# A change to a kernel

A Trainium2 kernel in raw Bass. Each change is traced through the code before it is run; then its result is given, and at the end why.

## The inputs

From the reference program:

~~~python
D_MODEL = 1024
BATCH = 1
SEQ = 128
DEPTH = 2
DEC_BATCH = 1
DEC_SEQ = 256
PAST_LEN = 128
GRID_W = 64
EPS = 1e-6
NEG_INF = -1e30
N_HEADS = 8
N_KV_HEADS = 2
GQA_GROUP = N_HEADS // N_KV_HEADS
HEAD_DIM = 64
ATTN_WIDTH = N_HEADS * HEAD_DIM
KV_WIDTH = N_KV_HEADS * HEAD_DIM
WINDOW = 128
BLOCK = 128
ROPE_THETA = 10000.0
SSD_HEADS = 8
SSD_HEADDIM = 64
SSD_WIDTH = SSD_HEADS * SSD_HEADDIM
SSD_GROUPS = 2
D_STATE = 64
BC_WIDTH = SSD_GROUPS * D_STATE
D_CONV = 5
CHUNK = 128
XBC_WIDTH = SSD_WIDTH + 2 * BC_WIDTH
MIX_WIDTH = ATTN_WIDTH + SSD_WIDTH
IN_WIDTH = ATTN_WIDTH + 2 * KV_WIDTH + XBC_WIDTH + SSD_WIDTH + 2 * SSD_HEADS
N_EXPERTS = 16
N_EXPERT_GROUPS = 4
EXPERTS_PER_GROUP = N_EXPERTS // N_EXPERT_GROUPS
TOP_K = 2
D_FF = 256
kernel_name = 'hybrid_diffusion_ssd_swa_moe_step'
~~~

The reference program's inputs, by name, type and shape:

~~~text
x_prompt: float32 [1, 128, 1024]
x_sample: float32 [1, 256, 1024]
cache_k: float32 [1, 2, 128, 2, 64]
cache_v: float32 [1, 2, 128, 2, 64]
state_ssm: float32 [1, 2, 2, 8, 64, 64]
c: float32 [1, 1024]
c_ctx: float32 [1024]
norm1_w: float32 [2, 1024]
norm2_w: float32 [2, 1024]
final_norm_w: float32 [1024]
w_ada: float32 [2, 1024, 6144]
b_ada: float32 [2, 6144]
w_in: float32 [2, 1024, 2064]
conv_w: float32 [2, 5, 768]
conv_b: float32 [2, 768]
attn_sink: float32 [2, 8]
dt_bias: float32 [2, 2, 8]
a_log: float32 [2, 2, 8]
d_skip: float32 [2, 8]
ssd_norm_w: float32 [2, 512]
w_out: float32 [2, 1024, 1024]
w_router: float32 [1024, 16]
router_bias: float32 [16]
w_gate: float32 [2, 16, 1024, 256]
w_up: float32 [2, 16, 1024, 256]
w_down: float32 [2, 16, 256, 1024]
~~~

## The kernel

This version passes the check below. Parts that the changes do not touch are left out, as marked.

~~~python
import concourse.bass as bass
from concourse import mybir
from contextlib import ExitStack
import numpy as np
P = 128
DM = 1024
KT = DM // P
DEPTH = 2
NT = 3
H = 8
HD = 64
KVH = 2
# ... lines 13 to 21 left out
E = 16
F = 256
CAP = 128
HALF = CAP // 2
FIXED = 4
# ... lines 27 to 31 left out
ADA_U, IN_U, OUT_U, MOE_U = 12, 4, 2, 24
# ... lines 33 to 52 left out
NB = len(BLOCKS)
# ... lines 54 to 62 left out
NEG = -1e30
SCALE = HD ** -0.5
def hybrid_step(nc, x_prompt, x_sample, cache_k, cache_v, state_ssm, c, c_ctx, norm1_w, norm2_w,
# ... lines 66 to 68 left out
    fp32, bf16, i32, u32 = mybir.dt.float32, mybir.dt.bfloat16, mybir.dt.int32, mybir.dt.uint32
# ... lines 70 to 73 left out
    with ctx:
        def sb(name, *shape):
            return ctx.enter_context(nc.sbuf_tensor(name, [P, *shape], fp32))
        def sem(name):
            return ctx.enter_context(nc.semaphore(name))
        ring = sb("ring", SLOTS, UNIT)
        x = sb("x", NT, DM)
        xn = sb("xn", NT, DM)
        mixed = xn
        acc = xn
        hT = sb("hT", KT, NT * P)
# ... lines 85 to 92 left out
        gate_at = ((xpad[:, 0:DM], xpad[:, DM:2 * DM]),
                   (xpad[:, 2 * DM:3 * DM], conv[:, :, :].rearrange("p m w -> p (m w)")[:, DM:2 * DM]))
        scT = conv[:, :, :].rearrange("p m w -> p (m w)")[:, 0:3 * 512].rearrange("p (n c) -> p n c", n=3)
        xs_tok = sb("xs_tok", NT, 512)
# ... lines 97 to 102 left out
        kz = xs_tok[:, :, :].rearrange("p t c -> p (t c)")[:, 0:2 * 4 * P].rearrange("p (a k c) -> p a k c", a=2, k=4)
        work = sb("work", 4, 512)
        xg = [ssd[:, i * DM:(i + 1) * DM] for i in range(3)] + [
            rot[:, :, :].rearrange("p a c -> p (a c)")[:, 0:DM]]
        xgT = work[:, :, :].rearrange("p (b a) c -> p b (a c)", b=2)
        fnw = xgT[:, 1, :]
        sil, hid, hidT = (xs_tok[:, i, :].rearrange("p (b c) -> p b c", b=2) for i in range(3))
        y_rows = qkv[:, :, :].rearrange("p t c -> p (t c)")[:, 0:2 * DM].rearrange("p (b c) -> p b c", b=2)
        onehot = conv[:, :, :].rearrange("p m w -> p (m w)")[:, 0:4 * NT * P // 2].bitcast(bf16).rearrange(
            "p (b t c) -> p b t c", b=4, t=NT)
        ident = sb("ident", P)
# ... lines 114 to 119 left out
        tok_id = ctx.enter_context(nc.sbuf_tensor("tok_id", [P, NT, 2], bf16))
        e_row = sb("e_row", E)
        idx = ctx.enter_context(nc.sbuf_tensor("idx", [P, E], u32))
        y_idx = ctx.enter_context(nc.sbuf_tensor("y_idx", [P, 2, NT], u32))
        rounds = ctx.enter_context(nc.sbuf_tensor("rounds", [P, DEPTH], i32))
        gw = sb("gw", 2, NT)
        wt = sb("wt", 2, NT)
# ... lines 127 to 136 left out
        modT = sb("modT", DEPTH, 48, 2)
        amod = sb("amod", 2 * DEPTH, KT, 2)
        wr = sb("wr", KT, E)
# ... lines 140 to 149 left out
        ss = sb("ss", 5, NT)
        rstd = sb("rstd", 5, NT)
# ... lines 152 to 171 left out
        ranks = qT[:, 2, :, :].rearrange("p a c -> p (a c)")
        count, count_key, rank = ranks[:, 0:E], ranks[:, 16:16 + E], ranks[:, 32:32 + RANKED]
        cap_row, base_row = ranks[:, 48:48 + E], ranks[:, 64:64 + E]
# ... lines 175 to 183 stand in the diff
        s_rows, s_x, s_small, s_state = sem("rows_landed"), sem("x_landed"), sem("small_landed"), sem("state_landed")
        s_snw, s_fnw = sem("snw_landed"), sem("fnw_landed")
        s_const = sem("consts_made")
        s_pool, s_dve = sem("pool_step"), sem("dve_step")
        s_zero, s_ctxs, s_order = sem("borders_zeroed"), sem("ctx_state_copied"), sem("expert_order_made")
        s_prmT, s_prm, s_cT, s_a = sem("prm_transposed"), sem("prm_copied"), sem("c_silu"), sem("a_made")
        s_ada, s_row, s_rowT, s_mod = (sem(n) for n in (
            "ada_mm", "ada_rows_copied", "ada_transposed", "mod_made"))
        s_ss, s_rstd, s_xn, s_tr, s_hA, s_hD = (sem(n) for n in (
# ... lines 193 to 206 left out
        s_sto, s_stoc, s_yoff, s_cdec, s_seg, s_dexp, s_scm, s_y = (sem(n) for n in (
            "state_out_transposed", "state_out_copied", "yoff_mm", "decay_rows", "seg_made", "decay_exp",
            "decay_scores", "y_mm"))
        s_brows = sem("bada_rows_landed")
        s_yv, s_gss, s_grs, s_ssd = (sem(n) for n in (
            "y_skip_made", "gated_sumsq", "gated_rstd", "ssd_done"))
        s_gt, s_gtc, s_gst = sem("gate_transposed"), sem("gate_cols_copied"), sem("gate_rows_stored")
        s_gate = [sem(f"gates_landed{w}") for w in range(2)]
# ... lines 215 to 221 stand in the diff
            "slot_tokens_made", "result_rows_made"))
        s_bt, s_btc, s_h = sem("h_transposed_back"), sem("h_rows_copied"), sem("h_rows_stored")
        gathered = [sem(f"gathered{i}") for i in range(4)]
        s_tx, s_xgc, s_gu, s_sil, s_hid, s_th, s_htc, s_dn, s_yc = (sem(n) for n in (
            "xg_transposed", "xgT_copied", "gate_up_mm", "silu_done", "hid_made", "hid_transposed",
            "hidT_copied", "down_mm", "y_copied"))
        y_stored = [sem(f"y_stored{i}") for i in range(2)]
        combined = [sem(f"results_gathered{i}") for i in range(NT)]
        RESULT_STEPS = 11
        s_rounds, o_pass, o_step, o_rows, o_add, o_c, o_pos, o_sel, o_c0 = (sem(n) for n in (
            "rounds_counted", "over_passed", "over_step", "over_rows", "over_added", "over_results", "over_positions", "over_column", "over_ids_copied"))
        o_oh, o_idm, o_idx, o_w, o_g, o_tx, o_xgc, o_gu, o_sil, o_hid, o_th, o_htc, o_dn, o_yc, o_yst = (
# ... lines 234 to 236 left out
        s_y_out, s_yst, s_out = sem("final_made"), sem("y_stored"), sem("stored")
        def slot(u):
            return ring[:, u % SLOTS, :].rearrange("p (k n) -> p k n", k=KT)
# ... lines 240 to 249 left out
        def grp(t):
            return min(t, 1)
# ... lines 252 to 254 left out
        router_psum = bank[7][:, 128:128 + NT * E]
        exp_rows = work[0:E, 0, 0:NT * P]
        PV_BANK = (5, 6, 5)
        ADA_BANK = 7
# ... lines 259 to 264 stand in the diff
        F0, F1, F2, F3, F4 = 100, 450, 550, 650, 1000
        rows = lambda w: w.rearrange("l (k p) -> (l k) p", p=P)
        by_row = lambda w: w.rearrange("(p k) f -> p (k f)", k=KT)
        done_rounds = {}
        def overflow(eng, l, step, start=None, stop=None, end=None):
# ... lines 270 to 285 left out
        def _(sp):
            def used(u):
                kind, n = ORDER[u]
                if kind == "ada":
                    return s_ada, n + 1
                if kind == "in":
# ... lines 292 to 298 stand in the diff
            def load(s, parts):
                for dst, src in parts:
                    sp.dma_start(dst, src).then_inc(landed[s], 16)
            def columns(u, w):
                v = w.rearrange("(k p) n -> p k n", p=P)
                if u >= SLOTS:
                    sp.wait_ge(*used(u - SLOTS))
# ... lines 306 to 322 left out
            for l in range(DEPTH):
# ... lines 324 to 343 left out
                sp.wait_ge(s_dn, NB * (l + 1))
                def again(e, q):
                    sp.wait_ge(o_dn, q + 1)
# ... lines 347 to 349 left out
                    sp.dma_start(ring[:, OVER_DN, 0:2 * DM].rearrange("p (f n) -> p f n", f=2),
                                 w_down[l, e].rearrange("(f p) n -> p f n", p=P)).then_inc(o_w, 16)
                def all_used(steps):
# ... lines 353 to 358 stand in the diff
                sp.dma_start(dst, xn[:, t, :]).then_inc(s_yst, 16)
            sp.wait_ge(s_yst, 16 * NT)
            sp.wait_ge(s_out, 16 * STORES * DEPTH)
        @block.gpsimd
        def _(pool):
            n = [0]
            def step(ins):
                n[0] += 1
                ins.then_inc(s_pool, 1)
                pool.wait_ge(s_pool, n[0])
# ... lines 369 to 400 left out
            for l in range(DEPTH):
# ... lines 402 to 453 left out
                for b in range(NB):
                    pool.wait_ge(s_idx, 2 * l + (1 if b < FIXED else 2))
                    if NB * l + b >= 4:
                        pool.wait_ge(s_tx, NB * l + b - 3)
                    pool.indirect_dma_start(
                        out=xg[b % 4], out_offset=None, in_=h_rows[:, :],
# ... lines 460 to 489 stand in the diff
            dma = act.dma_start
            act.sem_inc(s_yc, 2)
            for b in range(2):
                act.sem_inc(y_stored[b], 16)
            for dst, src in (
# ... lines 495 to 497 left out
                dma(dst, src).then_inc(s_rows, 16)
# ... lines 499 to 519 left out
            for dst, src in small:
                dma(dst, src).then_inc(s_small, 16)
# ... lines 522 to 549 stand in the diff
                act.wait_ge(s_gt, l + 1)
                act.activation(gate_cols[:, 0:n, :],
                               bank[ADA_BANK][0:2 * KT, 0:n * P].rearrange("r (n c) -> r n c", n=n),
                               ACT.Copy).then_inc(s_gtc, 1)
                act.wait_ge(s_gtc, l + 1)
                for g in range(2):
                    dma(gate_dram[k:k + n, g].rearrange("n b c -> b n c"), gate_cols[g::2, 0:n, :]).then_inc(s_gst, 16)
# ... lines 557 to 559 left out
                for w in range(2):
                    for g in range(2):
# ... lines 562 to 571 stand in the diff
                for t in range(NT):
                    act.wait_ge(s_q, NT * l + t + 1)
                    act.activation(qkv[:, t, 0:AW].rearrange("p (j a d) -> p a j d", a=2, d=HD),
                                   bank[t][:, :].rearrange("p (a j d) -> p a j d", a=2, d=HD),
                                   ACT.Copy).then_inc(s_qc, 1)
# ... lines 577 to 606 left out
                for t in range(NT):
                    nk = P if t == 0 else 3 * P
                    act.wait_ge(s_nm, NT * l + t + 1)
                    for h in range(H):
                        act.activation(probs[:, h, 0:nk], probs[:, h, 0:nk], ACT.Exp, scale=SCALE,
                                       bias=nm[:, t, h:h + 1], accum_out=rs[:, t, h:h + 1]).then_inc(s_exp, 1)
# ... lines 613 to 615 left out
                for i in range(4):
                    act.wait_ge(s_xtr, 5 * l + i + 1)
                    dst = xs_tok[:, i, :] if i < NT else b_tok[:, :, :].rearrange("p t c -> p (t c)")
# ... lines 619 to 644 left out
                for k in range(12):
# ... lines 646 to 648 left out
                    act.activation(work[:, k % 2, :], work[:, k % 2, :], ACT.Exp, scale=-1.0).then_inc(s_dexp, 1)
                    if k == 8:
                        ada_rows(l + 1)
                gates(l)
# ... lines 653 to 667 stand in the diff
                def silu(e, b):
                    act.wait_ge(s_gu, e + (NB * l + 1))
                    act.activation(sil[:, b, :], bank[b][:, 0:F], ACT.Silu).then_inc(s_sil, 1)
                def store(e, b, turn):
                    act.wait_ge(s_dn, e + (NB * l + 1))
                    act.wait_ge(y_stored[b], 16 * turn + (16 * (NB // 2) * l + 16))
                    for hf in range(2):
                        act.activation(y_rows[:, b, hf * 512:(hf + 1) * 512], bank[5 + hf][:, :],
                                       ACT.Copy).then_inc(s_yc, 1)
# ... lines 677 to 684 left out
                silu(NB - 1, 1)
                if l == DEPTH - 1:
# ... lines 687 to 699 stand in the diff
                    act.wait_ge(o_gu, q + 1)
                    act.activation(sil[:, 0, :], bank[0][:, 0:F], ACT.Silu).then_inc(o_sil, 1)
                    act.wait_ge(o_dn, q + 2)
                    for hf in range(2):
# ... lines 704 to 713 stand in the diff
            def step(ins):
                n[0] += 1
                ins.then_inc(s_dve, 1)
                dve.wait_ge(s_dve, n[0])
            dve.sem_inc(o_add, 1)
# ... lines 719 to 733 left out
            def modulation(i):
# ... lines 735 to 743 left out
                ins.then_inc(s_mod, 1)
                dve.wait_ge(s_mod, i + 1)
                if i == 0:
                    dve.wait_ge(s_prm, 1)
                for k in range(2 * DEPTH):
                    l, w = k // 2, k % 2
                    if a < 48 * l + 24 * w + 16 <= b:
                        dve.scalar_tensor_tensor(
# ... lines 752 to 776 stand in the diff
                for t in range(NT):
# ... lines 778 to 786 left out
                for m in range(XM):
                    dve.wait_ge(s_xbcc, XM * l + m + 1)
                    tap = lambda k: prm[:, 48 + 30 * l + 6 * k + m:49 + 30 * l + 6 * k + m]
                    bias = prm[:, 108 + 6 * l + m:109 + 6 * l + m]
# ... lines 791 to 813 left out
                def masked(t, h):
# ... lines 815 to 817 left out
                    dve.tensor_tensor_reduce(out=probs[:, h, 0:nk], in0=bank[(8 * t + h) % 3][:, 0:nk],
                                             in1=amask[:, m0:m0 + nk // P, :].rearrange("p a b -> p (a b)"),
                                             scale=1.0, scalar=2 * NEG, op0=ALU.add, op1=ALU.max,
# ... lines 821 to 877 left out
                def finish(t):
# ... lines 879 to 895 left out
                    for g in range(2):
                        zg = z[:, g * 256:(g + 1) * 256]
                        ins = dve.tensor_tensor_reduce(out=work[:, 2, g * 256:(g + 1) * 256], in0=zg, in1=zg, scale=1.0,
                                                       scalar=0.0, op0=ALU.mult, op1=ALU.add,
                                                       accum_out=gss[:, t, g:g + 1])
# ... lines 901 to 915 left out
                for kt in sorted(set(range(KT)) - set(MIX_ACT)):
# ... lines 917 to 932 stand in the diff
                dve.wait_ge(s_ret, l + 1)
                step(dve.tensor_scalar(R(0), router_psum, 1.0, None, ALU.add))
                step(dve.reciprocal(R(0), R(0)))
# ... lines 936 to 962 left out
                dve.tensor_tensor(R(5), R(3), R(2), ALU.add).then_inc(s_sel, 1)
# ... lines 964 to 967 left out
                                         op0=ALU.mult, op1=ALU.add)
# ... lines 969 to 975 stand in the diff
                    dve.tensor_tensor(onehot[:, e, :, :], rep(slots_f[:, :], NT), bc(rt[:, 1, :, e], CAP),
# ... lines 977 to 991 left out
                for b in range(FIXED, NB):
                    p, part = BLOCKS[b]
                    dve.wait_ge(s_idm, NB * l + b - 3)
                    w = CAP // len(part)
                    for i, k in enumerate(part):
                        last = dve.tensor_tensor(onehot[:, b % 4, :, i * w:(i + 1) * w], rep(slots_f[:, 0:w], NT),
# ... lines 998 to 1004 stand in the diff
                    step(dve.tensor_tensor(E3(R(6)), E3(R(1)), rep(base_row, NT), ALU.add))
                    for i, chosen in enumerate((3, 2)):
                        step(dve.tensor_tensor(R(5), R(chosen), R(0), ALU.mult))
                        dve.tensor_reduce(R(4)[:, 12 + 4 * i:12 + 4 * i + NT].unsqueeze(2), rt[:, 5, :, :],
                                          AX.X, ALU.add)
# ... lines 1010 to 1017 stand in the diff
                    dve.tensor_reduce(gw[:, 0, :].unsqueeze(2), rt[:, 6, :, :], AX.X, ALU.add)
                    step(dve.tensor_tensor(R(7), R(2), R(0), ALU.mult))
# ... lines 1020 to 1032 left out
                    for k in range(1, MORE):
                        step(dve.tensor_scalar(R(4)[:, 10:11], top, float(k * CAP), None, ALU.is_gt))
# ... lines 1035 to 1041 stand in the diff
                    for hf in range(2):
                        dve.tensor_copy(xgT[:, b, hf * 512:(hf + 1) * 512], bank[3 + hf][:, :]).then_inc(s_xgc, 1)
# ... lines 1044 to 1070 left out
                def again(e, q):
# ... lines 1072 to 1076 left out
                    dve.tensor_copy(R(4)[:, 16:17], bank[7][:, 64:65]).then_inc(o_c0, 1)
                    dve.wait_ge(o_c0, q + 1)
                    dve.tensor_tensor(idx[:, 0:1], R(4)[:, 16:17], bank[7][:, 65:66], ALU.add).then_inc(o_idx, 1)
                    dve.wait_ge(o_tx, q + 1)
                    dve.tensor_copy(xgT[:, 0, 0:512], bank[3][:, :])
                    dve.tensor_copy(xgT[:, 0, 512:1024], bank[4][:, :]).then_inc(o_xgc, 1)
                    dve.wait_ge(o_sil, q + 1)
                    dve.tensor_tensor(hid[:, 0, :], sil[:, 0, :], bank[0][:, F:2 * F], ALU.mult).then_inc(o_hid, 1)
# ... lines 1085 to 1125 stand in the diff
            pe.sem_inc(o_dn, 1)
            def arrived(u):
                pe.wait_ge(landed[u % SLOTS], 32 * (u // SLOTS + 1))
            pe.wait_ge(s_const, 1)
            pe.wait_ge(s_rows, 16 * 6)
            tr(bank[0][:, 0:120], prm_rows[0:120, :], ident[0:120, 0:120]).then_inc(s_prmT, 1)
# ... lines 1132 to 1149 left out
            def ada_columns(i):
                n = 2 * (ADA_CUT[i] - (0, *ADA_CUT)[i])
                pe.wait_ge(s_row, i + 1)
                for blk in range(ADA_BLK):
# ... lines 1154 to 1170 stand in the diff
                    last = tr(bank[ADA_BANK][0:2 * KT, k * P:(k + 1) * P],
                              modT[:, ll, 24 * w + 16:24 * w + 24, :].rearrange("p b g -> p (b g)"), ident[:, :])
# ... lines 1173 to 1175 left out
            tr(bank[1][:, 0:96], bada_rows[0:96, :], ident[0:96, 0:96]).then_inc(s_prmT, 1)
            ada(ADA_CUT[0])
            pe.wait_ge(s_iota, 2)
# ... lines 1179 to 1188 stand in the diff
                arrived(u + 1)
                if l == 0:
# ... lines 1191 to 1224 left out
                for t in range(NT):
# ... lines 1226 to 1231 left out
                    src = qkv[:, 0, 0:512] if t == 0 else rot[:, t - 1, 0:512]
# ... lines 1233 to 1382 left out
                for kt in range(KT):
# ... lines 1384 to 1387 left out
                    for t in range(NT):
                        last = tr(bank[MIX_BANK[kt]][:, t * P:(t + 1) * P], mixed[:, t, kt * P:(kt + 1) * P],
                                  ident[:, :])
# ... lines 1391 to 1418 stand in the diff
                mm(pos[:, E:2 * E], ones_b, chosen_b[:, 0, :], start=False, stop=False)
                for a in range(NT - 1):
                    last = mm(pos[:, 2 * E:3 * E], ones_b, chosen_b[:, a, :], start=False, stop=a == NT - 2)
                for a in range(NT):
                    last = mm(bank[7][:, 96:96 + E], ones_b, chosen_b[:, a, :], start=a == 0, stop=a == NT - 1)
# ... lines 1424 to 1430 stand in the diff
                    pe.wait_ge(s_oh, NB * l + e + 1)
                    slot_tokens(e % 4, e, s_idm)
# ... lines 1433 to 1538 left out
~~~

## The check

Each version is built for the chip and then run in the instruction-level simulator with its race detector on. The run must end, and the outputs must be finite and agree with the reference within bounds. A version can fail by a data race, a semaphore race, a deadlock, NaN or inf, wrong values, a read of memory that it has not written, or a refusal by the build. The simulator fills memory that was never written with NaN and refuses most reads of bytes that still belong to an earlier tile.

## Change 1, to the kernel above

~~~diff
--- before.py
+++ after.py
@@ -175,9 +175,12 @@
         order = ranks[:, 96:96 + RANKED].bitcast(i32)
         perm = ranks[:, 112:112 + RANKED * RANKED].rearrange("p (r e) -> p r e", r=RANKED)
         perm_tmp = ranks[:, 256:256 + RANKED * RANKED].rearrange("p (r e) -> p r e", r=RANKED)
+        over_wt = ranks[:, 440:440 + 2 * NT].rearrange("p (i t) -> p i t", i=2)
+        over_idx = ranks[:, 448:448 + 2 * NT].bitcast(u32).rearrange("p (i t) -> p i t", i=2)
         ranked_pos = ranks[:, 400:400 + NT * RANKED].rearrange("p (t r) -> p t r", t=NT)
         h_rows = nc.dram_tensor("h_rows", [NT * P, DM], fp32)
-        y_exp = nc.dram_tensor("y_exp", [E * CAP, DM], fp32)
+        y_exp = nc.dram_tensor("y_exp", [NB * CAP, DM], fp32)
+        y_over = nc.dram_tensor("y_over", [E * CAP, DM], fp32)
         gate_dram = nc.dram_tensor("gate_rows", [2 * DEPTH, 2, KT, P], fp32)
         bank = [ctx.enter_context(nc.psum_tensor(f"bank{i}", [P, 512], fp32)) for i in range(8)]
         landed = [sem(f"landed{i}") for i in range(SLOTS)]
@@ -215,7 +218,7 @@
         s_mt, s_mA, s_mD, s_o, s_oc, s_x1 = (sem(n) for n in (
             "mixed_transposed", "mixT_by_act", "mixT_by_dve", "out_mm", "out_gated", "x_updated"))
         s_r, s_re, s_ret = sem("router_mm"), sem("router_exp"), sem("router_exp_transposed")
-        s_w1, s_fin, s_xa, s_x2 = (sem(n) for n in ("second_weighted", "moe_gated", "moe_added", "x_complete"))
+        s_w1, s_fin, s_xa = (sem(n) for n in ("second_weighted", "moe_gated", "moe_added"))
         o_gated = sem("over_gated")
         s_iota, s_sel, s_pos, s_oh, s_idm, s_idx, s_yidx = (sem(n) for n in (
             "iotas_made", "experts_chosen", "positions_mm", "onehot_made", "ids_mm",
@@ -259,6 +262,9 @@
         MIX_BANK = (5, 6, 7, 1, 2, 0, 3, 4)
         MIX_ACT = (0, 1, 2, 3, 5)
         g_psum = lambda g: bank[5][:, 96:96 + NT * P] if g else bank[6][:, 0:NT * P]
+        NORM_BANK = (((3, 4), (5, 6), (7, 3)), ((6, 7), (0, 1), (6, 7)))
+        BACK_BANK = ((3, 4), (5, 0), (1, 6))
+        ROUTER_BANK = 2
         STORES = 2 + 4
         onesP = one[:, 0:1].broadcast_to([P, P])
         ones_b = one_b[:, 0:1].broadcast_to([P, P])
@@ -292,7 +298,8 @@
                     l, j = divmod(n, IN_U)
                     return ((s_q, NT * (l + 1)), (s_xbc, XM * l + 2), (s_xbc, XM * (l + 1)), (s_z, NT * (l + 1)))[j]
                 if kind == "out":
-                    return s_o, 3 * n + 3
+                    l, j = divmod(n, OUT_U)
+                    return s_o, 2 * NT * l + 5 + j
                 l, j = divmod(n, MOE_U)
                 pair, k = divmod(j, 3)
                 return (s_gu, NB * l + GU_BLOCK[2 * pair + k] + 1) if k < 2 else (s_dn, NB * l + DN_BLOCK[pair] + 1)
@@ -353,6 +360,8 @@
                     sp.wait_ge(o_dn, steps + 1)
                     sp.sem_inc(o_pass, 1)
                 overflow(sp, l, again, end=all_used)
+                if l + 1 < DEPTH:
+                    sp.wait_ge(combined[NT - 1], 32 * (l + 1))
             for t in range(NT):
                 sp.wait_ge(s_y_out, t + 1)
                 dst = y_prompt[0] if t == 0 else y_sample[0, (t - 1) * P:t * P, :]
@@ -460,30 +469,31 @@
                         in_offset=bass.IndirectOffsetOnAxis(ap=idx[:, b:b + 1], axis=0)
                     ).then_inc(gathered[b % 4], 16)
                 pool.wait_ge(s_tx, NB * (l + 1))
+                def result(dst, src, rows_of):
+                    return pool.indirect_dma_start(
+                        out=dst, out_offset=None, in_=src[:, :],
+                        in_offset=bass.IndirectOffsetOnAxis(ap=rows_of, axis=0))
                 def gather_again(e, q):
                     pool.wait_ge(o_idx, q + 1)
                     pool.sem_inc(o_pass, 1)
                     pool.indirect_dma_start(
                         out=xg[0], out_offset=None, in_=h_rows[:, :],
                         in_offset=bass.IndirectOffsetOnAxis(ap=idx[:, 0:1], axis=0)).then_inc(o_g, 16)
-                for b in range(2):
-                    pool.wait_ge(y_stored[b], 16 * (NB // 2) * (l + 1) + 16)
-                pool.wait_ge(s_yidx, l + 1)
-                def result(dst, i, t, blocks):
-                    return pool.indirect_dma_start(
-                        out=dst, out_offset=None, in_=y_exp[0:blocks * CAP, :],
-                        in_offset=bass.IndirectOffsetOnAxis(ap=y_idx[:, i, t:t + 1], axis=0))
-                for t in range(NT):
-                    result(xg[t], 0, t, NB).then_inc(combined[t], 16)
-                    result(acc[:, t, :], 1, t, NB).then_inc(combined[t], 16)
                 def gather_results(k):
                     pool.wait_ge(o_yst, 16 * E * k + 16 * E)
                     pool.wait_ge(o_rows, k + 1)
                     for j in range(2 * NT):
                         pool.wait_ge(o_add, 2 * NT * k + j + 1)
                         pool.sem_inc(o_pass, 1)
-                        result(xg[0], j % 2, j // 2, E).then_inc(o_c, 16)
+                        result(xg[0], y_over, over_idx[:, j % 2, j // 2:j // 2 + 1]).then_inc(o_c, 16)
+                    pool.wait_ge(o_add, 2 * NT * (k + 1) + 1)
                 overflow(pool, l, gather_again, stop=gather_results)
+                pool.wait_ge(s_yidx, l + 1)
+                for b in range(2):
+                    pool.wait_ge(y_stored[b], 16 * (NB // 2) * (l + 1) + 16)
+                for t in range(NT):
+                    result(xg[t], y_exp, y_idx[:, 0, t:t + 1]).then_inc(combined[t], 16)
+                    result(acc[:, t, :], y_exp, y_idx[:, 1, t:t + 1]).then_inc(combined[t], 16)
             norm_rstd(2 * DEPTH)
         @block.scalar
         def _(act):
@@ -522,28 +532,27 @@
             def ada_rows(i):
                 act.wait_ge(s_ada, ADA_CUT[i])
                 act.activation(ada_part, bank[ADA_BANK][:, :], ACT.Copy).then_inc(s_row, 1)
-            def sumsq(k):
+            def sumsq(k, t):
                 l = (k - 1) // 2
-                if k == 0:
+                if k % 2:
+                    act.wait_ge(s_x1, 2 * NT * l + 2 * t + 2)
+                    act.wait_ge(s_mt, KT * (l + 1))
+                elif k:
+                    act.wait_ge(s_xa, NT * l + t + 1)
+                else:
                     act.wait_ge(s_x, 32)
-                for t in range(NT):
-                    if k % 2:
-                        act.wait_ge(s_x1, 6 * l + 4 + t)
-                        act.wait_ge(s_mt, KT * (l + 1))
-                    elif k:
-                        act.wait_ge(s_x2, NT * (k // 2 - 1) + t + 1)
-                    act.activation(xn[:, t, :], x[:, t, :], ACT.Square,
-                                   accum_out=ss[:, k, t:t + 1]).then_inc(s_ss, 1)
-            def modulated(k):
+                act.activation(xn[:, t, :], x[:, t, :], ACT.Square,
+                               accum_out=ss[:, k, t:t + 1]).then_inc(s_ss, 1)
+            def modulated(k, t):
                 l, w = k // 2, k % 2
                 act.wait_ge(s_amod, k + 1)
                 for kt in range(0, KT, 2):
-                    act.wait_ge(s_tr, KT * k + kt + 1)
-                    for g, (a, b) in enumerate(((0, P), (P, 3 * P))):
-                        last = act.activation(hT[:, kt, a:b], bank[kt][:, a:b], ACT.Identity,
-                                              bias=modT[:, l, 24 * w + kt, g:g + 1],
-                                              scale=amod[:, k, kt, g:g + 1])
-                    last.then_inc(s_hA, 1)
+                    act.wait_ge(s_tr, 2 * NT * k + 2 * t + kt // 4 + 1)
+                    last = act.activation(hT[:, kt, t * P:(t + 1) * P],
+                                          bank[NORM_BANK[w][t][kt // 4]][:, kt % 4 * P:(kt % 4 + 1) * P], ACT.Identity,
+                                          bias=modT[:, l, 24 * w + kt, grp(t):grp(t) + 1],
+                                          scale=amod[:, k, kt, grp(t):grp(t) + 1])
+                last.then_inc(s_hA, 1)
             def gates(l):
                 n = len(GATES[l])
                 k = 2 * DEPTH - 1 if l else 0
@@ -562,10 +571,12 @@
                         dma(gate_at[w][g], gate_dram[2 * l + w, g].rearrange("b c -> (b c)").partition_broadcast(P)
                             ).then_inc(s_gate[w], 16)
             for l in range(DEPTH):
-                sumsq(2 * l)
                 if l == 0:
+                    for t in range(NT):
+                        sumsq(0, t)
                     ada_rows(0)
-                modulated(2 * l)
+                    for t in range(NT):
+                        modulated(0, t)
                 if l == 0:
                     act.wait_ge(s_small, 16 * SMALL)
                     act.activation(vec[:, :, 16:32], vec[:, :, 16:32], ACT.Exp).then_inc(s_a, 1)
@@ -653,15 +664,19 @@
                 for kt in MIX_ACT:
                     act.wait_ge(s_mt, KT * l + kt + 1)
                     act.activation(hT[:, kt, :], bank[MIX_BANK[kt]][:, 0:3 * P], ACT.Copy).then_inc(s_mA, 1)
-                sumsq(2 * l + 1)
-                modulated(2 * l + 1)
+                sumsq(2 * l + 1, 0)
+                for t in range(NT):
+                    if t:
+                        modulated(2 * l + 1, t - 1)
+                        sumsq(2 * l + 1, t)
+                modulated(2 * l + 1, NT - 1)
                 act.wait_ge(s_r, l + 1)
-                act.activation(exp_rows, bank[0][0:E, 0:NT * P], ACT.Exp, scale=-1.0).then_inc(s_re, 1)
+                act.activation(exp_rows, bank[ROUTER_BANK][0:E, 0:NT * P], ACT.Exp, scale=-1.0).then_inc(s_re, 1)
                 for t in range(NT):
                     for hf in range(2):
                         act.wait_ge(s_bt, 6 * l + 2 * t + hf + 1)
                         act.activation(xn[:, t, :].rearrange("p (k q) -> p k q", k=KT)[:, :, hf * HALF:(hf + 1) * HALF],
-                                       bank[1 + 2 * t + hf][:, :].rearrange("p (q k) -> p k q", k=KT),
+                                       bank[BACK_BANK[t][hf]][:, :].rearrange("p (q k) -> p k q", k=KT),
                                        ACT.Copy).then_inc(s_btc, 1)
                     act.wait_ge(s_btc, 6 * l + 2 * t + 2)
                     dma(h_rows[t * P:(t + 1) * P, :], xn[:, t, :]).then_inc(s_h, 16)
@@ -687,13 +702,8 @@
                     dma(fnw, final_norm_w.partition_broadcast(P)).then_inc(s_fnw, 16)
                 store(NB - 2, 0, NB // 2 - 1)
                 store(NB - 1, 1, NB // 2 - 1)
-                act.wait_ge(s_yidx, l + 1)
-                for t in range(NT):
-                    act.wait_ge(combined[t], 32 * (l + 1))
-                    act.activation(acc[:, t, :], acc[:, t, :], ACT.Copy, scale=wt[:, 1, t:t + 1]).then_inc(s_w1, 1)
                 def results_read(k):
-                    for t in range(NT):
-                        act.wait_ge(combined[t], 32 * (l + 1))
+                    act.wait_ge(y_stored[0], 16 * (NB // 2) * (l + 1) + 16)
                     act.wait_ge(o_add, 2 * NT * k + 1)
                     act.sem_inc(o_pass, 1)
                 def again(e, q):
@@ -704,10 +714,23 @@
                         act.activation(y_rows[:, 0, hf * 512:(hf + 1) * 512], bank[5 + hf][:, :],
                                        ACT.Copy).then_inc(o_yc, 1)
                     act.wait_ge(o_yc, 2 * q + 2)
-                    dma(y_exp[bass.ds(e * CAP, CAP), :], y_rows[:, 0, :]).then_inc(o_yst, 16)
+                    dma(y_over[bass.ds(e * CAP, CAP), :], y_rows[:, 0, :]).then_inc(o_yst, 16)
                     act.wait_ge(o_yst, 16 * q + 16)
                 overflow(act, l, again, start=results_read)
-            sumsq(2 * DEPTH)
+                def weighted(t):
+                    act.wait_ge(combined[t], 32 * (l + 1))
+                    act.activation(acc[:, t, :], acc[:, t, :], ACT.Copy, scale=wt[:, 1, t:t + 1]).then_inc(s_w1, 1)
+                k = 2 * (l + 1)
+                act.wait_ge(s_yidx, l + 1)
+                weighted(0)
+                for t in range(NT):
+                    if t + 1 < NT:
+                        weighted(t + 1)
+                    sumsq(k, t)
+                    if t and l + 1 < DEPTH:
+                        modulated(k, t - 1)
+                if l + 1 < DEPTH:
+                    modulated(k, NT - 1)
         @block.vector
         def _(dve):
             n = [0]
@@ -752,25 +775,26 @@
                             out=amod[:, k, :, :], in0=modT[:, l, 24 * w + 8:24 * w + 16, :], scalar=1.0,
                             in1=bc(prm[:, 16 * w + 8 * l:16 * w + 8 * l + 8], 2), op0=ALU.add, op1=ALU.mult
                         ).then_inc(s_amod, 1)
-            def normed(k):
-                for t in range(NT):
-                    dve.wait_ge(s_rstd, NT * k + t + 1)
-                    dve.tensor_scalar(xn[:, t, :], x[:, t, :], rstd[:, k, t:t + 1], None,
-                                      ALU.mult).then_inc(s_xn, 1)
-            def modulated(k):
+            def normed(k, t):
+                dve.wait_ge(s_rstd, NT * k + t + 1)
+                dve.tensor_scalar(xn[:, t, :], x[:, t, :], rstd[:, k, t:t + 1], None, ALU.mult).then_inc(s_xn, 1)
+            def modulated(k, t):
                 l, w = k // 2, k % 2
                 dve.wait_ge(s_amod, k + 1)
                 for kt in range(1, KT, 2):
-                    dve.wait_ge(s_tr, KT * k + kt + 1)
-                    for g, (a, b) in enumerate(((0, P), (P, 3 * P))):
-                        last = dve.tensor_scalar(hT[:, kt, a:b], bank[kt][:, a:b], amod[:, k, kt, g:g + 1],
-                                                 modT[:, l, 24 * w + kt, g:g + 1], ALU.mult, ALU.add)
-                    last.then_inc(s_hD, 1)
+                    dve.wait_ge(s_tr, 2 * NT * k + 2 * t + kt // 4 + 1)
+                    last = dve.tensor_scalar(hT[:, kt, t * P:(t + 1) * P],
+                                             bank[NORM_BANK[w][t][kt // 4]][:, kt % 4 * P:(kt % 4 + 1) * P],
+                                             amod[:, k, kt, grp(t):grp(t) + 1],
+                                             modT[:, l, 24 * w + kt, grp(t):grp(t) + 1], ALU.mult, ALU.add)
+                last.then_inc(s_hD, 1)
             for l in range(DEPTH):
-                normed(2 * l)
                 if l == 0:
+                    for t in range(NT):
+                        normed(0, t)
                     modulation(0)
-                modulated(2 * l)
+                    for t in range(NT):
+                        modulated(0, t)
                 if l == 0:
                     dve.wait_ge(s_a, 1)
                     step(dve.tensor_scalar(vec[:, :, 16:32], vec[:, :, 16:32], -1.0, None, ALU.mult))
@@ -917,16 +941,21 @@
                     dve.wait_ge(s_mt, KT * l + kt + 1)
                     dve.tensor_copy(hT[:, kt, :], bank[MIX_BANK[kt]][:, 0:3 * P]).then_inc(s_mD, 1)
                 dve.wait_ge(s_gate[0], 32 * (l + 1))
-                for k in range(6):
-                    hf, t = k // 3, k % 3
-                    dve.wait_ge(s_o, 6 * l + k + 1)
-                    dve.tensor_tensor(work[:, k % 4, :], bank[k][:, :],
-                                      gate_at[0][grp(t)][:, hf * 512:(hf + 1) * 512], ALU.mult).then_inc(s_oc, 1)
-                    dve.wait_ge(s_oc, 6 * l + k + 1)
-                    xx = x[:, t, hf * 512:(hf + 1) * 512]
-                    dve.tensor_tensor(xx, xx, work[:, k % 4, :], ALU.add).then_inc(s_x1, 1)
-                normed(2 * l + 1)
-                modulated(2 * l + 1)
+                def gated(t):
+                    for hf in range(2):
+                        k = 2 * t + hf
+                        dve.wait_ge(s_o, 6 * l + k + 1)
+                        dve.tensor_tensor(work[:, k % 4, :], bank[k][:, :],
+                                          gate_at[0][grp(t)][:, hf * 512:(hf + 1) * 512], ALU.mult).then_inc(s_oc, 1)
+                        dve.wait_ge(s_oc, 6 * l + k + 1)
+                        xx = x[:, t, hf * 512:(hf + 1) * 512]
+                        dve.tensor_tensor(xx, xx, work[:, k % 4, :], ALU.add).then_inc(s_x1, 1)
+                for t in range(NT):
+                    gated(t)
+                    if t:
+                        modulated(2 * l + 1, t - 1)
+                    normed(2 * l + 1, t)
+                modulated(2 * l + 1, NT - 1)
                 R = lambda i: rt[:, i, :, :].rearrange("p t e -> p (t e)")
                 G4 = lambda v: v.rearrange("p (a j) -> p a j", j=4)
                 E3 = lambda v: v.rearrange("p (t e) -> p t e", e=E)
@@ -969,7 +998,7 @@
                 step(dve.tensor_tensor(R(1), bank[7][:, 0:NT * E], R(5), ALU.mult))
                 def slot_tokens(a, b):
                     dve.wait_ge(s_idm, NB * l + b)
-                    v = bank[0 if a else 7][:, 64:64 + 2 * NB].rearrange("p (e i) -> p e i", i=2)
+                    v = bank[ROUTER_BANK if a else 7][:, 64:64 + 2 * NB].rearrange("p (e i) -> p e i", i=2)
                     step(dve.tensor_copy(R(4)[:, 16 + a:16 + b], v[:, a:b, 0]))
                     dve.tensor_tensor(idx[:, a:b], R(4)[:, 16 + a:16 + b], v[:, a:b, 1], ALU.add).then_inc(s_idx, 1)
                 for e in range(FIXED):
@@ -998,7 +1027,7 @@
                                                  bc(ranked_pos[:, :, RANK_AT[p][k]], w), ALU.is_equal)
                     last.then_inc(s_oh, 1)
                 slot_tokens(FIXED, NB)
-                def result_rows(step):
+                def result_rows(step, idx_of, wt_of):
                     dve.tensor_tensor(E3(R(0)), E3(R(1)), rep(cap_row, NT), ALU.is_le)
                     step(dve.tensor_scalar(R(6), R(1), 1.0, None, ALU.is_ge))
                     step(dve.tensor_tensor(R(0), R(0), R(6), ALU.mult))
@@ -1010,8 +1039,8 @@
                         step(dve.tensor_tensor(R(7), R(5), R(6), ALU.mult))
                         step(dve.tensor_reduce(R(4)[:, 4 * i:4 * i + NT].unsqueeze(2), rt[:, 7, :, :],
                                                AX.X, ALU.add))
-                        dve.tensor_tensor(wt[:, i, :], gw[:, i, :], R(4)[:, 12 + 4 * i:12 + 4 * i + NT], ALU.mult)
-                        step(dve.tensor_copy(y_idx[:, i, :], R(4)[:, 4 * i:4 * i + NT]))
+                        dve.tensor_tensor(wt_of[:, i, :], gw[:, i, :], R(4)[:, 12 + 4 * i:12 + 4 * i + NT], ALU.mult)
+                        step(dve.tensor_copy(idx_of[:, i, :], R(4)[:, 4 * i:4 * i + NT]))
                 top = R(4)[:, 8:9]
                 def combination():
                     step(dve.tensor_tensor(R(6), R(3), R(0), ALU.mult))
@@ -1035,7 +1064,7 @@
                         step(dve.tensor_tensor(R(4)[:, 9:10], R(4)[:, 9:10], R(4)[:, 10:11], ALU.add))
                     dve.tensor_copy(rounds[:, l:l + 1], R(4)[:, 9:10]).then_inc(s_rounds, 1)
                     dve.wait_ge(s_rounds, l + 1)
-                    result_rows(step)
+                    result_rows(step, y_idx, wt)
                     dve.sem_inc(s_yidx, 1)
                 def copy_rows(e, b):
                     dve.wait_ge(s_tx, e + (NB * l + 1))
@@ -1085,41 +1114,60 @@
                     dve.wait_ge(o_th, q + 1)
                     dve.tensor_copy(hidT[:, 0, :], bank[2][:, 0:F]).then_inc(o_htc, 1)
                 dve.wait_ge(s_gate[1], 32 * (l + 1))
-                for t in range(NT):
-                    a = acc[:, t, :]
-                    dve.wait_ge(s_w1, NT * l + t + 1)
-                    dve.wait_ge(combined[t], 32 * (l + 1))
-                    step(dve.scalar_tensor_tensor(out=a, in0=xg[t], scalar=wt[:, 0, t:t + 1], in1=a,
-                                                  op0=ALU.mult, op1=ALU.add))
-                    dve.tensor_tensor(a, a, gate_at[1][grp(t)], ALU.mult).then_inc(s_fin, 1)
-                    dve.wait_ge(s_fin, NT * l + t + 1)
-                    dve.tensor_tensor(x[:, t, :], x[:, t, :], a, ALU.add).then_inc(s_xa, 1)
-                dve.wait_ge(s_xa, NT * (l + 1))
                 def add_results(k):
                     n = [0]
                     def round_step(ins):
                         n[0] += 1
                         ins.then_inc(o_step, 1)
                         dve.wait_ge(o_step, k * RESULT_STEPS + n[0])
-                    result_rows(round_step)
+                    result_rows(round_step, over_idx, over_wt)
                     assert n[0] == RESULT_STEPS
                     dve.sem_inc(o_rows, 1)
                     for j in range(2 * NT):
                         t, i = j // 2, j % 2
                         dve.wait_ge(o_c, 16 * 2 * NT * k + 16 * (j + 1))
-                        dve.scalar_tensor_tensor(out=acc[:, t, :], in0=xg[0], scalar=wt[:, i, t:t + 1],
+                        dve.scalar_tensor_tensor(out=acc[:, t, :], in0=xg[0], scalar=over_wt[:, i, t:t + 1],
                                                  in1=gate_at[1][grp(t)], op0=ALU.mult, op1=ALU.mult).then_inc(o_gated, 1)
                         dve.wait_ge(o_gated, 2 * NT * k + j + 1)
                         dve.tensor_tensor(x[:, t, :], x[:, t, :], acc[:, t, :], ALU.add).then_inc(o_add, 1)
                         dve.wait_ge(o_add, 2 * NT * k + j + 2)
                     dve.sem_inc(o_pass, 1)
                 overflow(dve, l, again, start=next_round, stop=add_results)
-                dve.sem_inc(s_x2, NT)
-            dve.wait_ge(s_fnw, 16)
-            for t in range(NT):
-                dve.wait_ge(s_rstd, 2 * DEPTH * NT + t + 1)
-                dve.scalar_tensor_tensor(out=xn[:, t, :], in0=x[:, t, :], scalar=rstd[:, 2 * DEPTH, t:t + 1],
-                                         in1=fnw, op0=ALU.mult, op1=ALU.mult).then_inc(s_y_out, 1)
+                def weighted(t):
+                    a = acc[:, t, :]
+                    dve.wait_ge(s_w1, NT * l + t + 1)
+                    dve.wait_ge(combined[t], 32 * (l + 1))
+                    step(dve.scalar_tensor_tensor(out=a, in0=xg[t], scalar=wt[:, 0, t:t + 1], in1=a,
+                                                  op0=ALU.mult, op1=ALU.add))
+                def gated_result(t):
+                    a = acc[:, t, :]
+                    dve.tensor_tensor(a, a, gate_at[1][grp(t)], ALU.mult).then_inc(s_fin, 1)
+                def added(t):
+                    dve.wait_ge(s_fin, NT * l + t + 1)
+                    dve.tensor_tensor(x[:, t, :], x[:, t, :], acc[:, t, :], ALU.add).then_inc(s_xa, 1)
+                def final(t):
+                    dve.wait_ge(s_rstd, 2 * DEPTH * NT + t + 1)
+                    dve.scalar_tensor_tensor(out=xn[:, t, :], in0=x[:, t, :], scalar=rstd[:, 2 * DEPTH, t:t + 1],
+                                             in1=fnw, op0=ALU.mult, op1=ALU.mult).then_inc(s_y_out, 1)
+                k = 2 * (l + 1)
+                if l == DEPTH - 1:
+                    dve.wait_ge(s_fnw, 16)
+                weighted(0)
+                gated_result(0)
+                added(0)
+                for t in range(NT):
+                    if t + 1 < NT:
+                        weighted(t + 1)
+                    if l == DEPTH - 1:
+                        final(t)
+                    else:
+                        normed(k, t)
+                    if t + 1 < NT:
+                        gated_result(t + 1)
+                    if l < DEPTH - 1:
+                        modulated(k, t)
+                    if t + 1 < NT:
+                        added(t + 1)
         @block.tensor
         def _(pe):
             mm, tr = pe.matmul, pe.transpose
@@ -1154,17 +1202,23 @@
                     last = mm(bank[ADA_BANK][:, n * blk:n * (blk + 1)], ada_part[:, blk * P:(blk + 1) * P],
                               fold[:, 0:n], start=True, stop=True)
                 last.then_inc(s_rowT, 1)
-            def norm_transposes(k):
-                for t in range(NT):
-                    pe.wait_ge(s_xn, NT * k + t + 1)
-                for kt in range(KT):
-                    if k % 2 == 0 and kt == ADA_BANK:
-                        pe.wait_ge(s_mod, k // 2 + 1)
-                    for t in range(NT):
-                        last = tr(bank[kt][:, t * P:(t + 1) * P], xn[:, t, kt * P:(kt + 1) * P], ident[:, :])
+            def norm_ready(k, t):
+                pe.wait_ge(s_hA, NT * k + t + 1)
+                pe.wait_ge(s_hD, NT * k + t + 1)
+            def norm_transposes(k, t):
+                if k == 0 and t == 2:
+                    pe.wait_ge(s_mod, 1)
+                if k % 2 and t == 1:
+                    pe.wait_ge(s_oc, 2 * NT * (k // 2) + 2)
+                if t == 2:
+                    norm_ready(k, 0)
+                pe.wait_ge(s_xn, NT * k + t + 1)
+                for hf in range(2):
+                    for j in range(4):
+                        kt = 4 * hf + j
+                        last = tr(bank[NORM_BANK[k % 2][t][hf]][:, j * P:(j + 1) * P], xn[:, t, kt * P:(kt + 1) * P],
+                                  ident[:, :])
                     last.then_inc(s_tr, 1)
-                pe.wait_ge(s_hA, 4 * (k + 1))
-                pe.wait_ge(s_hD, 4 * (k + 1))
             def gate_rows(l):
                 pe.wait_ge(s_mod, l + 2)
                 for k, (ll, w) in enumerate(GATES[l]):
@@ -1179,10 +1233,13 @@
             ada_columns(0)
             for l in range(DEPTH):
                 u = IN_AT[l]
-                norm_transposes(2 * l)
                 tok = lambda kt, t: hT[:, kt, t * P:(t + 1) * P]
+                norm_transposes(2 * l, 0)
                 arrived(u)
                 for t in range(NT):
+                    if t + 1 < NT:
+                        norm_transposes(2 * l, t + 1)
+                    norm_ready(2 * l, t)
                     for kt in range(KT):
                         last = mm(bank[t][:, :], tok(kt, t), slot(u)[:, kt, :], start=kt == 0, stop=kt == KT - 1)
                     last.then_inc(s_q, 1)
@@ -1391,28 +1448,47 @@
                     last.then_inc(s_mt, 1)
                 pe.wait_ge(s_mA, len(MIX_ACT) * (l + 1))
                 pe.wait_ge(s_mD, (KT - len(MIX_ACT)) * (l + 1))
-                for hf in range(2):
-                    arrived(u + hf)
-                    for t in range(NT):
+                k = 2 * l + 1
+                def projected(t):
+                    for hf in range(2):
+                        if t == 0:
+                            arrived(u + hf)
                         for kt in range(KT):
-                            last = mm(bank[3 * hf + t][:, :], tok(kt, t), slot(u + hf)[:, kt, :],
+                            last = mm(bank[2 * t + hf][:, :], tok(kt, t), slot(u + hf)[:, kt, :],
                                       start=kt == 0, stop=kt == KT - 1)
                         last.then_inc(s_o, 1)
-                norm_transposes(2 * l + 1)
-                for kt in range(KT):
-                    last = mm(bank[0][0:E, 0:NT * P], wr[:, kt, :], hT[:, kt, :], start=kt == 0, stop=kt == KT - 1)
-                last.then_inc(s_r, 1)
-                for t in range(NT):
-                    if t == 1:
-                        pe.wait_ge(s_re, l + 1)
-                        for tt in range(NT):
-                            last = tr(router_psum[:, tt * E:(tt + 1) * E], exp_rows[:, tt * P:(tt + 1) * P],
-                                      ident[0:E, 0:E])
-                        last.then_inc(s_ret, 1)
+                def routed(t):
+                    norm_ready(k, t)
+                    if t == 0:
+                        pe.wait_ge(s_oc, 2 * NT * l + ROUTER_BANK + 1)
+                    for kt in range(KT):
+                        last = mm(bank[ROUTER_BANK][0:E, t * P:(t + 1) * P], wr[:, kt, :], tok(kt, t),
+                                  start=kt == 0, stop=kt == KT - 1)
+                    if t == NT - 1:
+                        last.then_inc(s_r, 1)
+                def back(t):
+                    if t < 2:
+                        pe.wait_ge(s_oc, 2 * NT * l + max(v for v in BACK_BANK[t]) + 1)
                     for hf in range(2):
                         for j in range(4):
-                            last = tr(bank[1 + 2 * t + hf][:, j * P:(j + 1) * P], tok(4 * hf + j, t), ident[:, :])
+                            last = tr(bank[BACK_BANK[t][hf]][:, j * P:(j + 1) * P], tok(4 * hf + j, t), ident[:, :])
                         last.then_inc(s_bt, 1)
+                projected(0)
+                projected(1)
+                norm_transposes(k, 0)
+                projected(2)
+                norm_transposes(k, 1)
+                routed(0)
+                routed(1)
+                back(0)
+                norm_transposes(k, 2)
+                routed(2)
+                back(1)
+                pe.wait_ge(s_re, l + 1)
+                for t in range(NT):
+                    last = tr(router_psum[:, t * E:(t + 1) * E], exp_rows[:, t * P:(t + 1) * P], ident[0:E, 0:E])
+                last.then_inc(s_ret, 1)
+                back(2)
                 pe.wait_ge(s_sel, l + 1)
                 pos = bank[7][:, 0:NT * E]
                 mm(pos, tri_b[:, :], chosen_b[:, :, :].rearrange("p t e -> p (t e)"), start=True, stop=False)
@@ -1424,7 +1500,7 @@
                 last.then_inc(s_pos, 1)
                 def slot_tokens(b, e, done):
                     for t in range(NT):
-                        last = mm(bank[7 if e < FIXED else 0][:, 64 + 2 * e:66 + 2 * e], onehot[:, b, t, :], tok_id[:, t, :],
+                        last = mm(bank[7 if e < FIXED else ROUTER_BANK][:, 64 + 2 * e:66 + 2 * e], onehot[:, b, t, :], tok_id[:, t, :],
                                   start=t == 0, stop=t == NT - 1)
                     last.then_inc(done, 1)
                 for e in range(NB):
~~~

### Trace

1. Hunks in order.
- `over_wt`, `over_idx` are added in `ranks` at columns 440..445 and 448..453. `y_exp` becomes NB*CAP rows, and `y_over` is new.
- `s_x2` goes. `NORM_BANK`, `BACK_BANK` and `ROUTER_BANK = 2` are new.
- SP: the release of `out` slots changes, and a wait on `combined[2]` is added.
- Pool: overflow now precedes the main gathers, and its gathers read `y_over` through `over_idx`.
- ACT: `sumsq(k, t)` and `modulated(k, t)` work per tile. Router and back banks change, overflow stores go to `y_over`, and `weighted` moves behind overflow.
- DVE: `normed`, `modulated` and `gated` work per tile, `result_rows` takes its destinations, and the combination tail is pipelined.
- PE: `norm_ready`, per-tile transposes, projection by tile into `bank[2 * t + hf]`, `routed`, `back`, and ids in bank 2.

2. `ranks` layout. `perm` starts at 112 and `perm_tmp` at 256, so disjoint slices need RANKED at most 12. `ranked_pos` then ends at 436 or before, and 440..453 is clear of it. `qT[:, 2, :, :]` is declared in a left-out line. `result_rows(round_step, over_idx, over_wt)` writes both before `dve.sem_inc(o_rows, 1)`, and Pool waits `o_rows >= k + 1`. The first read is covered.

3. `out` slot release. `projected(0)` gives s_o 1, 2; `projected(1)` 3, 4; `projected(2)` 5, 6. Slot u's last reader is number 5 and slot u+1's is number 6. `2 * NT * l + 5 + j` gives exactly 5, 6 in layer 0 and 11, 12 in layer 1.

4. Input norm, k=0. ACT issues three `sumsq`, then `ada_rows(0)`; DVE issues three `normed`, then `modulation(0)`. PE transposes t=0 into banks 3,4 and t=1 into 5,6, then runs `norm_ready(0,0)` and q tile 0 into bank 0. For t=2 it takes banks 7,3 after `s_mod >= 1` and `norm_ready(0,0)`. Is bank 3 overwritten early? s_hA >= 1 and s_hD >= 1 say both readers of tile 0 finished. `norm_ready(0,2)` precedes q tile 2, so later PSUM use finds all these banks read. For k=2 the s_mod wait is gone, but `gate_rows(0)` already waited `s_mod >= 2` on PE.

5. Counts of `s_tr`: two per tile, six per k. A reader of kt=0..3 at k=1, t=1 wants 6+2+0+1 = 9, and PE's first increment there is number 9. kt=4..7 want 10. At k=3, t=2 the values are 23 and 24. `s_hA` and `s_hD` give one per tile; k=3, t=2 is 12, as `norm_ready` asks.

6. Post-attention norm, layer 0.
- DVE: gated(0), normed(0), gated(1), modulated(0), normed(1), gated(2), modulated(1), normed(2), modulated(2).
- ACT: sumsq(0), modulated(0), sumsq(1), modulated(1), sumsq(2), modulated(2).
- PE: projected(0), projected(1), transposes(0), projected(2), transposes(1), routed(0), routed(1), back(0), transposes(2), routed(2), back(1).

Is there a cycle? transposes(0) wants s_xn 4, needing gated(0) and sumsq(0) (s_x1 >= 2). transposes(1) wants normed(1), behind modulated(0), whose s_tr is already issued. routed(1) wants modulated(1), behind gated(2), which wants s_o 6, also issued. No edge points backwards. `norm_rstd` is left out, but its consumers count it by tile.

7. Banks in that phase. transposes(1) write banks 0,1 after `s_oc >= 2`, when gated k=0,1 have read them. routed(0) writes bank 2 after `s_oc >= 3`. back(0) uses 3,4 after `s_oc >= 5`. back(1) uses 5,0 after `s_oc >= 6`, and bank 0's norm data were read before routed(1). transposes(2) reuse 6,7 after `norm_ready(k, 0)`. back(2) uses 1,6 after routed(2) saw tile 2 modulated, and `router_psum` in bank 7 has the same cover.

8. hT and xn reuse. modulated(0) overwrites hT columns 0..127 while projected(2) may still read columns 256..383: disjoint. modulated(2) follows s_tr of tile 2, after projected(2). sumsq overwrites `xn`, which is `mixed`; `act.wait_ge(s_mt, KT * (l + 1))` puts that after all mix transposes. ACT's row copies wait s_r and s_bt, after every norm transpose.

9. Do two engines read one bank at once? Yes. ACT reads kt=0 and DVE kt=1 from `bank[NORM_BANK[w][t][0]]`, for example bank 3 columns 0..127 and 128..255, released by the same s_tr. Formerly each kt had its own bank. The Trainium skill, page "PSUM — Partial Sum Buffer", says a ScalarE read beside a VectorE read in one bank and quadrant raises a collision on silicon. These are two reads of disjoint bytes, so no data race exists in the ordinary sense; it counts only if the check models the bank rule for reads. This exposure stays open.

10. Router bank reuse. `exp_rows` reads bank 2 and raises s_re; PE waits s_re before anything else writes bank 2. Ids for e >= FIXED go to columns `64 + 2 * e` onward, and DVE reads `bank[ROUTER_BANK if a else 7]`, which agrees. In the overflow path, bank 2 receives hidden transposes and DVE copies them under `o_th`; the ordinary block's PE lines are left out. DVE reads the ids in program order before any `copy_rows`. `start` on each id group clears bits only of finished groups.

11. Overflow before combination. Pool's `result(xg[0], y_over, ...)` waits `o_yst` for all 16 experts, so every row of `y_over` is stored. ACT's next round waits `o_add >= 2*NT*k + 1`, when the last gather has been consumed. `y_rows[:, 0]` needs its ordinary store finished: `y_stored[0] >= 16 * (NB // 2) * (l + 1) + 16` is that final value. The new `o_add >= 2*NT*(k+1)+1` keeps main gathers off `acc` and `xg[0]`. Main gathers now come after overflow on all three engines, and no overflow wait names `combined`. SP's new wait follows its own overflow part, so it closes no cycle.

12. Layer boundary.
- DVE: weighted(0), gate, add, weighted(1), normed(0), gate(1), modulated(0), add(1), weighted(2), normed(1), gate(2), modulated(1), add(2), normed(2), modulated(2).
- ACT: weighted(0), weighted(1), sumsq(0), weighted(2), sumsq(1), modulated(0), sumsq(2), modulated(1), modulated(2).

normed(1) needs s_xa 2, from add(1), earlier on DVE. PE's transposes(2) need ACT modulated(0), reached after sumsq(1). add(t) reads `acc[:, t, :]` before s_xa, and sumsq overwrites the alias only after it.

13. Losing `s_x2`. Overflow additions to x finish under `o_add` waits before `weighted(0)`; `s_xa` comes later on DVE, so sumsq sees them. For k=2 the wait is t+1, for k=4 it is 3+t+1: right. `final(t)` follows `s_fnw` and its own s_rstd. `gate_at[1]` is waited on before overflow.

14. The orders, counts and aliases close. The riskiest new access is step 9's shared-bank read, with no semaphore between the two engines. It is read against read, and PE's writes before it are closed by `s_tr`, its writes after it by `norm_ready`. Left-out lines that might count s_hA or s_tr the old way are a smaller risk. The forecast is a pass, with a bank conflict as the main alternative.

Verdict before the run: it passes the check (chance of passing: 69 in 100).

### Result

The version failed with a data race.

~~~text
PsumBankConflict: PSUM bank conflict (core 0): Activation READ(bank3) and the earlier DVE READ(bank3) both use PSUM bank 3, partitions 0-31, and nothing orders them: the earlier instruction is DVE instruction #20 and engine Activation is only synchronized with DVE instructions through #18.
Prior Instruction I-2347 : DVE TensorScalarPtr wait:S[xn_transposed]>=1 out=[dt.float32@hT_set+1152:[[3072, 128], [1, 128]]] in=[dt.float32@bank3_set+384:[[512, 128], [1, 128]], dt.float32@amod_set+6:[[64, 128], [1, 1]], dt.float32@modT_set+6:[[192, 128], [1, 1]]] op0=AluOpType.mult reverse0=False op1=AluOpType.add reverse1=False apply_transpose=False is_tensor_scalar_addr=False is_scalar_tensor_tensor=False is_tensor_tensor_scan=False negate_second_output=False 
Current Instruction I-1379 : ACT Activation wait:S[xn_transposed]>=1 out=[dt.float32@hT_set:[[3072, 128], [1, 128]]] in=[dt.float32@bank3_set:[[512, 128], [1, 128]], dt.float32@modT_set:[[192, 128], [1, 1]], dt.float32@amod_set:[[64, 128], [1, 1]], 0] func=ActivationFunctionType.Identity 
~~~

## Trying a fix

Step 9 already found this: the message names bank 3, Activation reading from column 0 and DVE instruction #20 from offset 384, kt=3, both behind `xn_transposed` >= 1. A repair must give each bank one reading engine per tile; splitting kt by halves does it in both norms.

~~~diff
--- before.py
+++ after.py
@@ -547,5 +547,5 @@
                 l, w = k // 2, k % 2
                 act.wait_ge(s_amod, k + 1)
-                for kt in range(0, KT, 2):
+                for kt in range(KT // 2):
                     act.wait_ge(s_tr, 2 * NT * k + 2 * t + kt // 4 + 1)
                     last = act.activation(hT[:, kt, t * P:(t + 1) * P],
@@ -782,5 +782,5 @@
                 l, w = k // 2, k % 2
                 dve.wait_ge(s_amod, k + 1)
-                for kt in range(1, KT, 2):
+                for kt in range(KT // 2, KT):
                     dve.wait_ge(s_tr, 2 * NT * k + 2 * t + kt // 4 + 1)
                     last = dve.tensor_scalar(hT[:, kt, t * P:(t + 1) * P],
~~~

ACT now reads only the first bank of each `NORM_BANK` pair and DVE only the second. Bank 3 passes from ACT in tile 0 to DVE in tile 2 through `norm_ready(0, 0)` and `s_tr`. All eight kt stay covered, and `s_hA` and `s_hD` still rise once per tile. A second fault in left-out bank users or at the layer boundary may have been hidden, but the printed orders close, so a pass is likelier. Chance of passing: 77 in 100.

The patched version failed with a data race.

~~~text
RaceCondition: Single-core race (core 0)
WRITE(hT) without proper synchronization with prior op WRITE(hT) that updates results_gathered2 to 16, but this WRITE only waited on results_gathered2 >= 0. The prior op is SDMA packets on SWDGE queue 0 (qPoolDynamic) engines 0,1,2,3,4,5,6,7,8,9,10,11,12,13,14,15 (#20 on engine 0).
Prior Instruction I-1052 :  PL DMACopy out=[dt.float32@hT_set+2048:[[3072, 128], [1, 1024]]] in=[dt.float32@y_exp_set:[[1024, 1536], [1, 1024]], dt.uint32@y_idx_set+2:[[6, 128], [1, 1]], R[Pool_last_index_1050]] queue=qPoolDynamic mode=Copy oob_is_err=True cce_op=AluOpType.bypass single_packet=False ant_dge_precooked=False  update:S[results_gathered2]+=16
[cut]
~~~

### A second try, on top of the first

The bank conflict is gone, and a fault it hid now shows. The prior op writes `hT_set+2048`, 1024 elements, with `y_idx_set+2`: that is `result(xg[2], ...)`, so `ssd`, declared in a left-out line, lies on `hT`. The printed message is cut before the current instruction, likely DVE's `modulated(2, 0)`. For tile 0, kt=6 starts at 6 * 384 = 2304, inside `xg[2]`. In the new tail DVE runs `modulated(k, 0)` before `weighted(2)`, hence before its wait on `combined[2]`, and would also destroy the rows `weighted(2)` reads. A repair must put all three `weighted` reads before the first write of `hT`. Lagging `modulated` one tile, as ACT already does, supplies that for DVE's own writes. Moving `xg[2]`'s rows elsewhere would rest on more left-out aliases.

~~~diff
--- before.py
+++ after.py
@@ -1165,8 +1165,10 @@
                     if t + 1 < NT:
                         gated_result(t + 1)
-                    if l < DEPTH - 1:
-                        modulated(k, t)
+                    if t and l < DEPTH - 1:
+                        modulated(k, t - 1)
                     if t + 1 < NT:
                         added(t + 1)
+                if l < DEPTH - 1:
+                    modulated(k, NT - 1)
         @block.tensor
         def _(pe):
~~~

DVE now reaches `modulated(k, 0)` after `weighted(2)`, which waits `combined[2]`. ACT's writes there follow its own three waits, and `s_tr` of tile 0 puts them after `weighted(1)`; its kt 0..3 end below `xg[2]`. PE issues the transposes of tile 1 before `norm_ready` of tile 0, so the lag closes no cycle, and counts stay. Further left-out aliases at the layer boundary are the main risk; a pass is likelier. Chance of passing: 80 in 100.

The patched version passed the check.

The runs confirm both faults gone in the check; the patched version was not run on a chip. It cures them. It gives up DVE's `modulated(k, 0)` ahead of `weighted(2)`; its `modulated(k, 1)` now also follows `normed(k, 2)`, though `weighted(2)` already preceded it. The current instruction of the second message is cut; that it is DVE's `modulated(2, 0)` is read from the printed order, and the last patch, which moves only DVE's `modulated`, bears it out. "A repair must give each bank one reading engine per tile" is too strict: a wait that orders the two engines' reads would also remove the conflict. "A repair must put all three `weighted` reads before the first write of `hT`" is false: DVE's kt 6 and 7 reach `xg[2]`, while ACT's kt 0..3 may still be written before DVE's `weighted(2)`.

## Why change 1 failed

The first fault is decided by the PSUM bank rule, given by the first message and by the Trainium skill's page "PSUM — Partial Sum Buffer": two engines in one bank and quadrant conflict, reads against reads included. Before the change each kt had its own `bank[kt]`, so splitting kt between ACT and DVE by parity was harmless. By that page a chip is harmed when the reads overlap in time: error 1004 and mostly wrong data in the readers. No chip run is shown.

The second fault is decided by reuse of memory: bytes that a DMA fills may be written again only once the writing engine is ordered after the DMA's completion, here by a wait on its completion count, and its rows have been read. Before the change DVE combined all three tiles first. `normed(2 * l)` and `modulated(2 * l)` came in the next pass of the layer loop, after every wait on `combined[t]` and every read of `xg[t]`. Pipelining the tail by tile removed that.

The trace in hindsight. Step 9 reached the exact place of the first fault: ACT on kt=0 and DVE on kt=1 in bank 3, "released by the same s_tr". It also cited the rule for two reads. It then assumed that disjoint read-only bytes are no race "in the ordinary sense" and left it to whether the check models the bank rule. The rule it had cited needs no shared bytes, and the first result shows that the check applies it to reads.

Step 14 repeated the fault as the "riskiest new access" and called the semaphores around PE's writes a closure. `s_tr` and `norm_ready` order PE against the readers, not ACT against DVE. The pass was therefore forecast over a fault already in hand.

Step 12 lists DVE's `modulated(0)` before `weighted(2)`, which is the order behind the second fault, but tests only the alias of `acc` on `xn`. The printed `xg` places tiles 0 to 2 in `ssd`, whose declaration is left out, so step 14's "orders, counts and aliases close" was not shown for them, and it is false. The result of the first try showed that `ssd` shares `hT`. The counts in steps 3 and 5 and the order in step 6 hold on recount.

To carry over. When a change packs several PSUM tiles into one bank, check that the ACT and DVE readers are split by bank, rather than by the old index parity, or ordered by a wait. Two engines' reads of disjoint columns in one bank and quadrant, released by one PE increment and not ordered between themselves, are still a bank conflict. When a change pipelines a tail by tile, check each early write against every buffer that later tiles have still to read, aliases included.
